# A change to a kernel

A Trainium2 kernel in raw Bass. Each change is traced through the code before it is run; then its result is given, and at the end why.

## The inputs

From the reference program:

~~~python
D_MODEL = 1024
BATCH = 1
SEQ = 512
DEPTH = 1
N_MIXERS = 2
N_HYENA_LAYERS = (DEPTH + N_MIXERS - 1) // N_MIXERS
N_NA_LAYERS = DEPTH // N_MIXERS
GRID_W = 64
RMS_EPS = 1e-6
HY_SHORT_CONV = 3
HY_EMB_DIM = 33
HY_N_BANDS = (HY_EMB_DIM - 1) // 2
HY_FILTER_WIDTH = 64
HY_FAST_DECAY_PCT = 0.3
HY_SLOW_DECAY_PCT = 1.5
HY_DECAY_TARGET = 1e-2
NA_HEADS = 16
NA_HEAD_DIM = D_MODEL // NA_HEADS
NA_KH = 8
NA_KW = 16
FFN_HIDDEN = -(-8 * D_MODEL // (3 * 256)) * 256
DEPTH_2 = 2
CHUNK = 64
N_MEM = 256
A_GROUPS = 4
A_GROUP_DIM = 128
A_WIDTH = A_GROUPS * A_GROUP_DIM
A_BLOCK = 128
FOX_HEADS = 8
FOX_HEAD_DIM = 64
FOX_WIDTH = FOX_HEADS * FOX_HEAD_DIM
Q_BLOCK = 128
POOL_WINDOWS = (2, 4, 8, 16)
POOL_GROUP_DIM = 128
POOL_WIDTH = len(POOL_WINDOWS) * POOL_GROUP_DIM
CONV_WIDTH = 512
CONV_K = 3
MIX_WIDTH = 1024
EVEN_IN = 2 * A_WIDTH + 3 * FOX_WIDTH + FOX_HEADS
ODD_IN = POOL_WIDTH + 3 * CONV_WIDTH
XA_HEADS = 4
XA_HEAD_DIM = 128
XA_WIDTH = XA_HEADS * XA_HEAD_DIM
def setup_inputs(seed=0):
    out = dict(first_inputs(seed))
    for name, value in second_inputs(seed + 1).items():
        if name != "x":
            out[name + "_2"] = value
    return out
def setup_inputs(seed=0):
    import zlib
    import numpy as np
    out = dict(_drawn_inputs(seed))
    spreads = {}
    factors = {'norm_ffn': 2.74,
     'hy_f_b1': 8.0,
     'hy_f_b2': 8.0,
     'hy_f_b3': 8.0,
     'hy_f_freq': 8.0,
     'g_xa_2': 8.0,
     'g_mem_2': 5.503,
     'xa_gq_2': 8.0,
     'xa_gk_2': 8.0,
     'e_g_qn_2': 6.017,
     'e_g_kn_2': 5.236,
     'o_s_pool_2': 2.932}
    for name, (base, spread) in spreads.items():
        noise = np.random.default_rng([zlib.crc32(name.encode()), seed]).standard_normal(out[name].shape)
        drawn = base * np.exp(spread * noise) if base else spread * noise
        out[name] = __import__('jax').numpy.asarray(drawn.astype(out[name].dtype))
    for name, factor in factors.items():
        out[name] = (out[name] * factor).astype(out[name].dtype)
    return out
~~~

## The kernel

This version passes the check below. Parts that the changes do not touch are left out, as marked.

~~~python
import math
from contextlib import ExitStack, contextmanager
import numpy as np
import concourse.bass as bass
from concourse import mybir
P = 128
T = 512
D = 1024
KT = D // P
TT = T // P
FF = -(-(8 * D) // (3 * 256)) * 256
FT = FF // P
# ... lines 13 to 15 left out
BLK_HALVES = (slice(0, HALF_BLK), slice(HALF_BLK, BLK))
EPS = 1e-6
NEG = -1e30
HEADS, HD = 8, 64
# ... lines 20 to 23 left out
PI_BELOW = 3.1415925
NF = 2 * T
HALF = D // 2
# ... lines 27 to 30 left out
PARAM_64 = ["e_g_qn_2", "e_g_kn_2", "hy_f_b1", "hy_f_b2", "hy_f_b3", "hy_f_freq"]
# ... lines 32 to 43 left out
def shape_constants():
# ... lines 45 to 58 left out
    w = f32(2.0 * math.pi) * np.arange(T, dtype=f32) / f32(T)
    bands = np.linspace(1e-4, 15, 16, dtype=f32)
    arg = bands[:, None] * w[None, :]
    feat = np.concatenate([t[None, :], np.cos(arg), -np.sin(arg)]).astype(f32)[:, even_odd]
    n = even_odd.astype(f64)
    ang = math.pi * ((n[:, None] * (2.0 * np.arange(256) + 1.0)[None, :]) % (2 * NF)) / NF
# ... lines 65 to 67 left out
    return {"const_a": a, "const_b": b, "const_feat": feat,
# ... lines 69 to 101 left out
    def __init__(self, sem, step=1):
        self.sem, self.step, self.n, self.i, self.per = sem, step, 0, None, 0
# ... lines 104 to 110 left out
def counted_loop(eng, trips, counts):
    start = {c: c.n for c in counts}
    with eng.Fori(0, trips) as i:
# ... lines 114 to 119 left out
def build(nc, ins, out):
# ... lines 121 to 154 left out
    sq_at = base[0]
    sq = at("sq", [P, T])
    decay_r = at("decay_r", [104, T], F32R, offset=sumsq_at)
    region = base[0]
    def c(name, n, lo=0):
        return ca[:, CA[name] + lo:CA[name] + lo + n]
    def par(name, k=0, rows=P):
        return param[0:rows, COL[name] + k:COL[name] + k + 1]
    ident = c("ident", P)
    def area(start=None):
        pos = [region if start is None else start]
        def put(name, shape, dtype=F32):
            t = at(name, shape, dtype, offset=pos[0])
            pos[0] += -(-4 * int(np.prod(shape[1:])) // 32) * 32
            return t
        return put, pos
    put, _ = area()
    x_tok = put("x_tok", [P, TT, D])
    row_a = put("param_rows_a", [P, P])
    row_b = put("param_rows_b", [P, P])
    put, pos = area()
    x0_at = pos[0]
    x0 = put("x0", [P, KT, T])
    s_t_at = pos[0]
    s_t = put("s_t", [P, KT, T])
    c_hi = at("c_hi", [P, KT, T], F32R, offset=x0_at)
    c_lo = at("c_lo", [P, KT, T], F32R, offset=s_t_at)
    eo_at = pos[0]
    e_hi = put("e_hi", [P, TT, HALF], F32R)
    e_lo = put("e_lo", [P, TT, HALF], F32R)
    o_hi = put("o_hi", [P, TT, HALF], F32R)
    o_lo = put("o_lo", [P, TT, HALF], F32R)
    zpad_at = pos[0]
# ... lines 188 to 195 stand in the diff
    prod = late_h("prod", [P, 2, HALF])
    g_pm = at("g_pm", [P, 2, 2, 2, HALF], offset=tmp_at)
    padded, _ = area(tmp_at)
    zbuf = [padded(f"zpad{j}", [P, T + 2]) for j in range(2)]
    tap_abs = tmp[3:5]
    net, _ = area(zpad_at)
    window = [net(f"window{j}", [P, HALF]) for j in range(2)]
    tap0 = net("tap0", [P, HALF])
# ... lines 204 to 212 stand in the diff
    x_again = at("x_again", [P, TT, D], offset=zpad_at)
    y_hi, y_lo, y_raw = [], [], []
    e_hi, e_lo, o_hi, o_lo = [[first, at(f"{name}1", [P, TT, HALF], F32R, offset=a_at + 4 * TT * HALF * i)]
                              for i, (name, first) in enumerate((("e_hi", e_hi), ("e_lo", e_lo), ("o_hi", o_hi), ("o_lo", o_lo)))]
    for half, start in enumerate((eo_at, a_at)):
        y_lo_at = start + 8 * 4 * HALF
        y_hi.append(at(f"y_hi{half}", [P, 8, HALF], F32R, offset=start))
        y_lo.append(at(f"y_lo{half}", [P, 8, HALF], F32R, offset=y_lo_at))
        y_raw.append(at(f"y_raw{half}", [P, 8, HALF], offset=y_lo_at))
    put, _ = area()
    h_hi = put("h_hi", [P, FT, T], F32R)
    h_lo = put("h_lo", [P, FT, T], F32R)
    put, pos = area()
    u_t = put("u_t", [P, 4, T])
    g_tok = put("g_tok", [P, TT, T])
    late, _ = area()
    k_hi = late("k_hi", [P, 4, T], F32R)
    k_lo = late("k_lo", [P, 4, T], F32R)
    q_hi = put("q_hi", [P, 4, T], F32R)
    q_lo = put("q_lo", [P, 4, T], F32R)
    v_at = pos[0]
    v_hi = put("v_hi", [P, TT, PAIRS, 3 * HD], F32R)
    v_lo = put("v_lo", [P, TT, PAIRS, 3 * HD], F32R)
    late, _ = area(v_at)
    q_raw = late("q_raw", [P, TT, T])
    sel_r = put("sel_r", [104, HEADS], F32R)
    ident_r = put("ident_r", [P, P], F32R)
    sel_raw = put("sel_raw", [104, HEADS])
    row_small = put("row_small", [P, P])
    masks = at("masks", [P, 3 * P], F32R, offset=sq_at)
    mask_r, mask_0 = masks[:, 0:2 * P], masks[:, P:3 * P]
    assert pos[0] <= region + MIXED_AT
    put, pos = area(region + MIXED_AT)
# ... lines 246 to 262 left out
    def turned(pt, p, qt, j=None):
        t, qs = pt[qt // 2][p % len(pt[qt // 2])], slice(qt % 2 * P, (qt % 2 + 1) * P)
# ... lines 265 to 270 left out
    put, pos = area()
# ... lines 272 to 291 left out
    put, _ = area()
# ... lines 293 to 297 left out
    put, _ = area(region + MIXED_AT)
# ... lines 299 to 311 left out
    acc_free = sem("acc_free")
# ... lines 313 to 317 left out
    sine_ready = sem("sine_ready")
# ... lines 319 to 325 left out
    y_lo_ready, y_lo_late = sem("y_lo_ready"), sem("y_lo_late")
    pool_step = sem("pool_step")
    sq_ready = sem("sq_ready")
    pe_input = sem("pe_input")
    dve_step = sem("dve_step")
    out_done = sem("out_done")
    in_x = [sem(f"in_x{j}") for j in range(4)]
    in_ident, in_const, in_filter = sem("in_ident"), sem("in_const"), sem("in_filter")
    in_gain, in_param = sem("in_gain"), sem("in_param")
    in_half = [sem(f"in_half{h}") for h in range(2)]
    in_even, in_pool = sem("in_even"), sem("in_pool")
    in_x_again = sem("in_x_again")
    in_mem = [sem(f"in_mem{n}") for n in range(2)]
    g_scaled, raw_scaled = sem("g_scaled"), sem("raw_scaled")
    sums_inverted, probs_scaled = sem("sums_inverted"), sem("probs_scaled")
    values_ready = sem("values_ready")
    DOWN = [(0, 8), (8, 15), (15, 22)]
    assert DOWN[-1][1] == FT
    FOX_BLOCK = 18 + FT + 12 + 11 + 2
    CROSS_BLOCKS = [FOX_BLOCK + 2, FOX_BLOCK + 2 + 8 + FT + 12 + 8 + 4]
    n_blocks = [0]
    block_outs = []
    mark, acc_mark = {}, {}
    def small_inputs(eng):
        r = 8
        for name, n in PARAM_A[1:] + PARAM_B:
            a = ins[name]
            if len(a.shape) > 1:
                a = a.rearrange({2: "a b -> (a b)", 3: "a b c -> (a b c)"}[len(a.shape)])
            dst, r0 = (row_a, r) if r < P else (row_b, r - P)
            eng.dma_start(dst[r0:r0 + n, :], a.rearrange("(r c) -> r c", c=P)).then_inc(in_param, 16)
            r += n
        for name in PARAM_64:
            eng.dma_start(row_b[r - P:r - P + 1, :].rearrange("a (two c) -> a two c", two=2),
# ... lines 360 to 374 stand in the diff
    @block.tensor
    def _(pe):
        lo_seen, acc_freed, aux_freed = Count(w_lo_ready), Count(acc_free), Count(aux_free)
        inputs, squares, scaled = Count(pe_input), Count(sq_ready), Count(probs_scaled)
        n_acc, n_aux, scores = [0], [0], [0]
        def block_done(outs):
            block_outs.append(outs + scores[0] if outs else 0)
            if outs:
                scores[0] = 0
        def open_acc(name=None):
            acc_mark[name] = n_acc[0]
            if n_acc[0] >= 4:
                pe.wait_ge(acc_free, acc_freed.next())
            n_acc[0] += 1
            return acc[:, (n_acc[0] - 1) % 4, :]
        def open_aux(name=None):
            if n_aux[0] >= 4:
                pe.wait_ge(aux_free, aux_freed.next())
            mark[name] = n_aux[0]
            n_aux[0] += 1
            return aux[:, (n_aux[0] - 1) % 4, :]
        def aux_result(name):
            pe.wait_ge(aux_free, mark[name] + 1)
        def operand(k=1):
            pe.wait_ge(pe_input, inputs.next(k))
        def second_half():
            pe.wait_ge(w_lo_ready, lo_seen.next())
        def block_in(k, width, whole=False):
            pe.wait_ge(w_lo_ready, lo_seen.next(2 if whole else 1))
            s = len(block_outs) % 2
            return [w[s][:, 0:k * width].rearrange("p (k c) -> p k c", k=k) for w in (w_hi, w_lo)]
        def exact(o, l_hi, l_lo, r_hi, r_lo, start, stop):
            nc.tensor.matmul(o, l_hi, r_hi, start=start, stop=False)
            nc.tensor.matmul(o, l_hi, r_lo, start=False, stop=False)
# ... lines 409 to 411 left out
        def wide_block(r_hi, r_lo, kt=KT, outs=2, between=None, wait_from=KT, n=T, rows=P, name=None,
                       inside=None, each=None, low_from=KT):
            wh, wl = block_in(kt, rows * outs, whole=kt * rows * outs <= HALF_BLK)
            for o in range(outs):
                bank = open_acc((name, o))
                for k in range(kt):
# ... lines 418 to 425 left out
                    if o == 0 and k * rows * outs == HALF_BLK:
                        second_half()
                    cs = slice(o * rows, (o + 1) * rows)
                    last = exact(bank[0:rows, 0:n], wh[:, k, cs], wl[:, k, cs], r_hi[:, k, 0:n], r_lo[:, k, 0:n],
# ... lines 430 to 434 left out
        def token_blocks(l_hi, l_lo, tiles, name=None, between=None, inside=None):
            banks = []
            for b in range(2):
                wh, wl = block_in(4, 512)
                for t in range(tiles):
# ... lines 440 to 443 left out
                    for k in range(4):
                        if t == 0 and k == 2:
                            second_half()
                        ts = slice(t * P, (t + 1) * P)
# ... lines 448 to 454 left out
                if between and b == 0:
                    between()
        def stats(sums=sumsq, wait=True):
            if wait:
                pe.wait_ge(acc_free, n_acc[0] - 2)
            bank = open_aux("stats")
            nc.tensor.matmul(bank, ones[:, :], sums[:, :], start=True, stop=True).then_inc(aux_ready, 1)
        def stats_columns(*sums):
            bank = open_aux("stats_columns")
            for j, s in enumerate(sums):
                for t in range(TT):
                    last = nc.tensor.matmul(bank[:, TT * j + t:TT * j + t + 1], s[:, t * P:(t + 1) * P], ones[:, 0:1],
                                            start=True, stop=True)
            last.then_inc(aux_ready, 1)
        def transposes(name, parts, in_acc=False):
            bank = open_acc(name) if in_acc else open_aux(name)
            for j, part in enumerate(parts):
                n = part.shape[0]
                last = nc.tensor.transpose(bank[:, j * P:j * P + n], part, ident[0:n, 0:n])
            last.then_inc(acc_ready if in_acc else aux_ready, 1)
        def plain(name, l, r, rows=P, n=T):
            bank = open_aux(name)
            nc.tensor.matmul(bank[0:rows, 0:n], l, r, start=True, stop=True).then_inc(aux_ready, 1)
        def out_projection(r_hi, r_lo, ready=0, after_first=None, low_from=KT):
            for j in range(4):
                wide_block(r_hi, r_lo, wait_from=ready if j == 0 else KT, low_from=low_from if j == 0 else KT)
                if j == 0 and after_first:
                    after_first()
        def memory_transposes(layer):
            pe.wait_ge(in_mem[layer], 16)
            for j in range(4):
                transposes(("mem", layer, j),
                           [mem[:, m, k * P:(k + 1) * P] for k in (2 * j, 2 * j + 1) for m in range(2)])
# ... lines 488 to 494 stand in the diff
        def x_transposes(k):
            if k % 2 == 0:
                pe.wait_ge(in_x[k // 2], 16)
            transposes(("x", k), [x_tok[:, t, k * P:(k + 1) * P] for t in range(TT)])
        def parameters():
# ... lines 500 to 520 stand in the diff
            aux_result(("x", KT - 1))
            stats(wait=False)
        for b in range(12):
            between = {0: x_stats, 1: lambda: layer(1)}.get(b)
            each = (lambda k: x_transposes(k + 3) if k + 3 < KT else None) if b == 0 else None
            if b - 1 in TAPS_AFTER:
                between = lambda b=b: taps(*TAPS_AFTER[b - 1])
            wide_block(a_hi, a_lo, between=between, wait_from=0 if b == 0 else KT, each=each)
            if b == 2:
                layer(2)
        def signal(half, in_acc):
            for t in range(TT):
                par, j = t // 2, t % 2
                transposes(("s", half, t), [s_t[:, 4 * half + ct, 256 * j:256 * (j + 1)]
                                            .rearrange("c (n two) -> c two n", two=2)[:, par, :] for ct in range(4)],
                           in_acc=in_acc)
        def tap_norms():
            pe.wait_ge(tap_sum, 2 * TT)
            for j in range(3):
                open_aux(("no norm", j))
            bank = open_aux("norms")
            assert mark["norms"] % 4 == 3
            for h, sums in enumerate((sumsq, sq)):
                for ct in range(4):
                    last = nc.tensor.matmul(bank[:, 4 * h + ct:4 * h + ct + 1], sums[:, ct * P:(ct + 1) * P], ones[:, 0:1],
                                            start=True, stop=True)
            last.then_inc(aux_ready, 4)
        def forward(what, half, f, in_acc, middle=None):
            for par in range(2):
                if par and middle:
                    middle()
                for trig in range(2):
                    name = (what, half, f, 2 * par + trig)
                    if what == "G":
# ... lines 555 to 557 left out
                    bank = open_acc(name) if in_acc else open_aux(name)
                    cs = slice(256 * trig + P * f, 256 * trig + P * (f + 1))
                    for n in (2 * par, 2 * par + 1):
                        last = exact(bank, fwd_hi[:, n, cs], fwd_lo[:, n, cs], r_hi[:, n, :], r_lo[:, n, :],
                                     n == 2 * par, n == 2 * par + 1)
                    last.then_inc(acc_ready if in_acc else aux_ready, 1)
        def inverse(half, in_acc):
            banks = [open_acc(("y", half, ct)) if in_acc else open_aux(("y", half, ct)) for ct in range(4)]
            for j in range(2):
# ... lines 567 to 570 left out
                for ct in range(4):
                    cs = slice(ct * P, (ct + 1) * P)
                    for odd in range(2):
                        ns = slice(256 * odd, 256 * (odd + 1))
# ... lines 575 to 610 left out
        def swiglu(last=False):
# ... lines 612 to 619 left out
            for pair in range(4):
                banks = []
                for k0, k1 in DOWN:
                    wh, wl = block_in(k1 - k0, 256)
                    for o in range(2):
                        if k0 == 0:
                            banks.append(open_acc())
                        cs = slice(o * P, (o + 1) * P)
# ... lines 628 to 651 left out
        def even_roots():
            operand()
            for first in (40, 44):
                bank = open_aux("roots")
# ... lines 656 to 659 left out
        def gmlp(g):
            bank = open_aux(("gmlp", g))
# ... lines 662 to 676 left out
        bank = open_acc("f")
        open_acc("f spare")
# ... lines 679 to 692 left out
        def mixed_values(p):
# ... lines 694 to 696 left out
            bank = open_aux(("O", p))
            for i in range(2):
                hi, lo = [pt[i][p % len(pt[i])] for pt in (pt_hi, pt_lo)]
                kts = 2 + 2 * i
                for kt in range(kts):
                    qs = slice(P if kt == kts - 1 else 0, 2 * P)
                    out_cs = slice(2 * P * i + qs.start, 2 * P * (i + 1))
                    for j in range(2):
                        cs = slice(HD * j, HD * j + P)
# ... lines 706 to 708 left out
        for what, p, qt in FOX_PE:
            n = P * (qt + 1)
            if what == "S":
# ... lines 712 to 714 left out
                for l, r in ((q_hi, k_hi), (q_hi, k_lo), (q_lo, k_hi)):
                    for j in range(2):
                        rows = slice(HD * j, HD * (j + 1))
                        nc.tensor.matmul(banks[j][:, 0:n], l[rows, p, qt * P:(qt + 1) * P], r[rows, p, 0:n],
                                         start=l is q_hi and r is k_hi, stop=False)
                for j in range(2):
                    h, rows = 2 * p + j, slice(HD * j, HD * j + 40)
                    nc.tensor.matmul(banks[j][:, 0:n], sel_r[rows, h:h + 1].to_broadcast([40, P]), decay_r[rows, 0:n],
# ... lines 723 to 730 left out
                    transposes(("T", p, qt, 0), tiles[0] + tiles[1])
                else:
                    for j in range(2):
                        transposes(("T", p, qt, j), tiles[j])
# ... lines 735 to 737 left out
        banks = [open_acc(("mixed", o)) for o in range(2)]
        for o in range(2):
            cs = slice(o * P, (o + 1) * P)
# ... lines 741 to 749 left out
        for o in range(2):
            cs, k = slice(o * P, (o + 1) * P), KT - 1
# ... lines 752 to 756 left out
        def cross(layer):
# ... lines 758 to 761 left out
            def query_columns(first):
                bank = open_aux("query_columns")
# ... lines 764 to 773 left out
            def scores_of(h, parts=(0, 1)):
                acc_result((("query", layer, h // 2), h % 2))
                for j in parts:
                    bank = open_acc(("cross", layer, h, j))
                    scores[0] += 1
                    for e in range(2):
                        qs = slice((2 * j + e) * P, (2 * j + e + 1) * P)
# ... lines 781 to 788 left out
            def mix(h):
# ... lines 790 to 792 left out
                hs = slice(h * P, (h + 1) * P)
                bank = open_aux(("mixed", layer, h))
# ... lines 795 to 807 left out
            value_banks = [open_aux(("value", layer, m)) for m in range(2)]
            def values(b):
                wh, wl = block_in(4, 512)
                for m in range(2):
                    ms = slice(m * P, (m + 1) * P)
# ... lines 813 to 836 left out
            def crossed(k, outs):
                aux_result(("mixed", layer, k))
                for o in outs:
                    cs = slice(o * P, (o + 1) * P)
# ... lines 841 to 858 left out
        def pool_products(gs):
            for g in gs:
                operand()
                plain(("pool", g), w_pool[:, g, :], pooled[g][:, :])
# ... lines 863 to 873 left out
    def _(dve):
        V = nc.vector
# ... lines 876 to 889 left out
        def step(ins):
            signal_with(ins, steps)
            settle()
# ... lines 893 to 903 left out
        def free_acc(ins, again=False):
# ... lines 905 to 907 left out
        def take_aux():
            settle()
            dve.wait_ge(aux_ready, aux_done.next())
            n_aux[0] += 1
            return aux[:, (n_aux[0] - 1) % 4, :]
        def free_aux(ins, again=False):
# ... lines 914 to 916 left out
        def inverse_root(dst, src, n, scratch, psum, eps):
# ... lines 918 to 923 left out
            yield from newton(dst, half, t)
        def newton(dst, half, t):
            step(V.tensor_scalar(dst.bitcast(I32), half.bitcast(I32), -0.5, float(0x5F3759DF - (1 << 22) - (1 << 31)),
                                 ALU.mult, ALU.add))
            for n_step in range(3):
                step(V.tensor_tensor(t, dst, dst, ALU.mult))
                step(V.tensor_tensor(t, t, half, ALU.mult))
                yield V.scalar_tensor_tensor(dst, t, 1.5, dst, ALU.subtract, ALU.mult)
        def root(dst, src, n, scratch, psum=True, last=step, eps=EPS):
            for j, ins in enumerate(inverse_root(dst, src, n, scratch, psum, eps)):
                (last if j == 2 else step)(ins)
        NEWTON = (tmp[2][:, :], tmp[3][:, :])
        def stats():
            root(rstd[:, :], take_aux(), D, NEWTON)
# ... lines 938 to 946 left out
                ins = V.tensor_copy(sumsq[:, :], bank)
            else:
                ins = V.tensor_tensor(sumsq[:, :], sumsq[:, :], bank, ALU.add)
            free_acc(ins, again=True)
        def add_square(k, sums, square, last=None):
            last = last or (for_pe if k == KT - 1 else step)
            if k == 0:
                last(V.tensor_copy(sums[:, :], square[:, :]))
            else:
                last(V.tensor_tensor(sums[:, :], sums[:, :], square[:, :], ALU.add))
        def residual(next_gain, after_second=None):
            add = lambda k, bank: V.tensor_tensor(x[:, k, :], x[:, k, :], bank, ALU.add)
            normed_sum(add, next_gain, after_second)
        def normed_sum(add, next_gain, after_second=None):
            late = []
            for k in range(KT):
                bank = take_acc()
                for_act(add(k, bank))
                settle()
                if late:
                    squares_of(*late.pop())
                operand_low(k, par(*next_gain(k)))
                late.append((k, bank))
                if k == 1 and after_second:
                    squares_of(*late.pop())
                    after_second()
            squares_of(*late.pop())
        step(V.memset(ones[:, :], 1.0))
        free_aux(V.tensor_copy(param[:, 0:8], take_aux()[:, 0:8]), again=True)
        for k in range(KT):
            bank, gain = take_aux(), par("norm_mix", k)
            acted()
            for_pe(V.scalar_tensor_tensor(a_lo[:, k, :], bank, gain, a_hi[:, k, :].bitcast(F32), ALU.mult, ALU.subtract))
# ... lines 980 to 993 stand in the diff
            return param[:, COL["hy_conv_w"] + 24 * i:COL["hy_conv_w"] + 24 * (i + 1)]
        conv_bias = small[:, 104:128]
        step(V.tensor_tensor(conv_bias, conv_weight(0), conv_weight(1), ALU.add))
        step(V.tensor_tensor(conv_bias, conv_bias, conv_weight(2), ALU.add))
        step(V.tensor_tensor(conv_bias, conv_bias, param[:, COL["hy_b_in"]:COL["hy_b_in"] + 24], ALU.mult))
        step(V.tensor_tensor(conv_bias, conv_bias, param[:, COL["hy_conv_b"]:COL["hy_conv_b"] + 24], ALU.add))
        z_formed, pairs_formed = Count(z_ready), Count(eo_formed)
        def normed_z(row, e):
            bank, z = take_acc(), zbuf[e]
            V.tensor_scalar(z[:, 0:T + 2:T + 1], par("hy_b_in", row).to_broadcast([P, 2]), -1.0, None, ALU.mult)
            signal_with(V.tensor_tensor(z[:, 1:T + 1], bank, rstd[:, :], ALU.mult), z_formed)
            return bank
        def convolved(part, ct, e, bank):
            z, row = zbuf[e], part * KT + ct
            acted()
            step(V.scalar_tensor_tensor(bank, z[:, 1:T + 1], par("hy_conv_w", 24 + row), bank, ALU.mult, ALU.add))
            dst = (x0[:, ct, :], s_t[:, ct, :], bank)[part]
            ins = V.scalar_tensor_tensor(dst, z[:, 2:T + 2], par("hy_conv_w", 48 + row), bank, ALU.mult, ALU.add)
            if part == 2:
                step(ins)
                ins = V.tensor_tensor(s_t[:, ct, :], bank, s_t[:, ct, :], ALU.mult)
            free_acc(ins)
        def taps(half, n):
            acted()
            banks = [take_aux() for _ in range(2)]
            V.tensor_tensor(tap0[:, :], banks[0], window[0][:, :], ALU.mult)
            step(V.tensor_tensor(banks[1], banks[1], window[1][:, :], ALU.mult))
            if n == 0:
                step(V.memset(banks[1][0:1, :], 0.0))
            if half:
                dve.wait_ge(eo_ready, 2 * (n + 1))
            spare = 2 if (half, n) == (1, TT - 1) else 0
            aux_done.next(spare)
            aux_read.next(2 + spare)
            n_aux[0] += spare
# ... lines 1029 to 1031 left out
        for b in range(12):
            j, part = b // 3, b % 3
            bank = normed_z(part * KT + 2 * j, 0)
            if b in (1, 2):
                layer_argument(b)
            if b - 1 in TAPS_AFTER:
                taps(*TAPS_AFTER[b - 1])
            convolved(part, 2 * j, 0, bank)
            bank = normed_z(part * KT + 2 * j + 1, 1)
            convolved(part, 2 * j + 1, 1, bank)
# ... lines 1042 to 1058 left out
        def signal(half, in_acc):
            banks = take_four(in_acc)
            for b in (slice(0, 2), slice(2, 4)):
# ... lines 1062 to 1069 left out
        def both(bank):
            return bank.to_broadcast([P, 2, HALF])
# ... lines 1072 to 1108 left out
        def gated(half, ct, in_acc):
            k = 4 * half + ct
            bank = (take_acc() if in_acc else take_aux()).rearrange("p (two n) -> p two n", two=2)
# ... lines 1112 to 1141 left out
        ts = slice(5, 8, 2)
# ... lines 1143 to 1155 left out
        normed_sum(lambda k, bank: V.scalar_tensor_tensor(x[:, k, :], bank, par("hy_b_out", k), x[:, k, :], ALU.add, ALU.add),
# ... lines 1157 to 1173 left out
        def final_residual():
            gains = slice(COL["norm_final"], COL["norm_final"] + KT), slice(COL["g_mix_2"], COL["g_mix_2"] + KT)
# ... lines 1176 to 1192 left out
        free_aux(V.tensor_copy(sums, take_aux()[:, 0:8]), again=True)
# ... lines 1194 to 1196 left out
        for j, ins in enumerate(newton(small[:, 40:48], small[:, 60:68], small[:, 68:76])):
# ... lines 1198 to 1200 left out
        free_aux(V.tensor_copy(rstd[:, :], take_aux()), again=True)
        for i in range(3):
            free_acc(V.tensor_tensor(tmp[i][:, :], take_acc(), rstd[:, :], ALU.mult))
        rms1 = take_aux()
        for k in range(KT):
            ins = V.scalar_tensor_tensor(x[:, k, :], x[:, k, :], par("norm_final", k), rms1, ALU.mult, ALU.mult)
        free_aux(ins)
        free_acc(V.tensor_tensor(tmp[3][:, :], take_acc(), rstd[:, :], ALU.mult))
        free_aux(V.tensor_copy(w_sp[:, :, :].rearrange("p g t -> p (g t)"), take_aux()), again=True)
# ... lines 1210 to 1222 left out
        ins = V.tensor_tensor(gate[:, :], f_bank[0:8, :], rstd[0:8, :], ALU.mult)
# ... lines 1224 to 1238 left out
        def spatial_gate(g):
            bank = take_aux()
            step(V.scalar_tensor_tensor(bank.rearrange("p (n t) -> p n t", n=TT), bank.rearrange("p (n t) -> p n t", n=TT),
                                        par("e_g_v_2", g), bs_bc[:, g:g + 1, :].to_broadcast([P, TT, P]), ALU.mult, ALU.add))
# ... lines 1243 to 1249 left out
        def normalized_heads(raw, first, end):
# ... lines 1251 to 1255 left out
            cs = slice(8 * first, 8 * end)
# ... lines 1257 to 1268 left out
        def heads_low(hi, lo, gain):
            for i in range(PAIRS):
                bank = take_aux()
                acted()
                free_aux(V.scalar_tensor_tensor(lo[:, i, :], bank, gain, hi[:, i, :].bitcast(F32), ALU.mult, ALU.subtract))
        step(V.tensor_scalar(small[:, 1:2], par("e_g_qn_2"), HD ** -0.5, None, ALU.mult))
# ... lines 1275 to 1290 left out
        heads_low(k_hi, k_lo, par("e_g_kn_2"))
# ... lines 1292 to 1325 left out
        def memory(layer):
# ... lines 1327 to 1329 left out
            for j in range(4):
                bank = take_aux()
                acted()
                for e in range(2):
                    k = 2 * j + e
                    ins = V.scalar_tensor_tensor(m_lo[:, k, :], bank[:, e * M:(e + 1) * M], par("g_mem_2", 8 * layer + k),
# ... lines 1336 to 1340 left out
        def cross(layer):
            key_gain, rk, rq = small[:, 1:2], small[:, 32:40], small[:, 96:112]
            step(V.scalar_tensor_tensor(key_gain, par("xa_gq_2", layer), XD ** -0.5, par("xa_gk_2", layer),
# ... lines 1344 to 1361 left out
            for m in range(2):
                bank = take_aux()
                acted()
                ms = slice(m * P, (m + 1) * P)
# ... lines 1366 to 1368 left out
            def columns(first):
                bank = take_aux()
                eps, cs = small[:, 72:76], slice(4 * first, 4 * first + 8)
# ... lines 1372 to 1403 left out
            def turned_low(h):
                for j in range(2):
                    bank = take_aux()
                    acted()
                    js = slice(j * M, (j + 1) * M)
# ... lines 1409 to 1421 left out
            def mixed_low(h):
                bank = take_aux()
# ... lines 1424 to 1431 left out
            value_banks = [take_aux() for _ in range(2)]
# ... lines 1433 to 1457 left out
        for g, w in enumerate((2, 4, 8, 16)):
            free_acc(V.tensor_tensor(zp[0][:, 16:], take_acc(), rstd[:, :], ALU.mult), again=True)
            src = zp[0]
            for s in range(g + 1):
                dst = zp[1 + s % 2]
                d = 1 << s
                step(V.tensor_tensor(dst[:, 16:], src[:, 16:], src[:, 16 - d:16 + T - d], ALU.add))
                src = dst
# ... lines 1466 to 1474 left out
        def gated_conv_out(j):
            for e in range(2):
                i = 2 * j + e
                t0 = tmp[e][:, :]
                step(V.tensor_scalar(t0, xg[e][:, 0:T], par("o_conv_w_2", i), None, ALU.mult))
                for tap in (1, 2):
                    step(V.scalar_tensor_tensor(t0, xg[e][:, tap:tap + T], par("o_conv_w_2", 4 * tap + i), t0,
# ... lines 1482 to 1489 left out
        for j in range(2):
            gated_conv_in(j)
            if j == 0:
                for g in range(4):
                    bank = take_aux()
                    acted()
                    ins = V.scalar_tensor_tensor(yo_lo[:, g, :], bank, par("o_s_pool_2", g), yo_hi[:, g, :].bitcast(F32),
# ... lines 1497 to 1501 left out
        def last_residual():
            def add(k):
                free_acc(V.tensor_tensor(x[:, k, :], x[:, k, :], take_acc(), ALU.add))
            def turned_out(k):
                free_aux(V.tensor_copy(o_tok[:, :, k * P:(k + 1) * P], take_aux().rearrange("p (t c) -> p t c", t=TT)))
# ... lines 1507 to 1516 left out
    def _(act):
        S = nc.scalar
# ... lines 1519 to 1528 left out
                outs = block_outs[b - 2]
                if outs:
                    act.wait_ge(acc_ready, outs_done.next(outs))
                else:
                    act.wait_ge(w_passed, passed.next())
            for half in BLK_HALVES:
                S.activation(w_hi[b % 2][:, half], w_raw[b % 2][:, half], ACT.Copy).then_inc(w_hi_ready, 1)
            n_split[0] += 1
        def result(ins):
            ins.then_inc(act_result, 1)
        def step(ins):
            ins.then_inc(act_step, 1)
            act.wait_ge(act_step, steps.next())
        def given(k=1):
            act.wait_ge(act_input, inputs.next(k))
        def evacuated(k=1):
            act.wait_ge(acc_free, evac.next(k))
        def new_x(k, gain, also=None):
            bank = acc[:, evac.n % 4, :]
            evac.next()
            given()
            result(S.activation(a_hi[:, k, :], x[:, k, :], ACT.Copy, scale=gain))
            if also:
                also(k)
            result(S.activation(bank, x[:, k, :], ACT.Square))
        def residual(gain, blocks=4, per=2, after_second=None):
            for b in range(blocks):
                for k in range(per * b, per * (b + 1)):
                    new_x(k, par(*gain(k)))
                    if k == per * (b + 1) - 1:
                        split_next()
                    if k == 1 and after_second:
                        after_second()
        act.dma_start(ca[:, 0:P], ins["const_a"][:, 0:P]).then_inc(in_ident, 16)
# ... lines 1563 to 1569 stand in the diff
            n = mark[("x", k)]
            act.wait_ge(aux_ready, n + 1)
            if k >= 2:
                act.wait_ge(aux_free, n - 1)
            S.activation(tmp[k % 2][:, :], aux[:, n % 4, :], ACT.Square)
            if k == 0:
                act.wait_ge(aux_free, n)
            result(S.activation(a_hi[:, k, :], aux[:, n % 4, :], ACT.Copy, scale=par("norm_mix", k)))
        split_next()
# ... lines 1579 to 1585 stand in the diff
            result(ins_)
        def even_odd_hi(half, n):
            S.activation(e_hi[half][:, n, :], eo[:, 0, n, :], ACT.Copy)
            S.activation(o_hi[half][:, n, :], eo[:, 1, n, :], ACT.Copy).then_inc(eo_hi_ready, 1)
        def tap_halves(half, n):
            last = mark[("taps", half, n, 1)]
            act.wait_ge(eo_formed, TT * half + n + 1)
            if (half, n) != (0, 0):
                act.wait_ge(tap_sum, TT * half + n)
            S.activation(tap_abs[0][:, :], tap0[:, :], ACT.Abs)
            S.activation(tap_abs[1][:, :], aux[:, last % 4, :], ACT.Abs)                .then_inc(aux_free, 4 if (half, n) == (1, TT - 1) else 2)
            if half == 0:
                even_odd_hi(0, n)
            if (half, n) == (0, TT - 1):
                half_inputs(act, 1)
        for b in range(12):
            j, part = b // 3, b % 3
            for e in range(2):
                if e:
                    if b == 0:
                        split_next()
                    if b in (1, 2):
                        sine(b)
                    if b - 1 in TAPS_AFTER:
                        tap_halves(*TAPS_AFTER[b - 1])
                row = part * KT + 2 * j + e
                act.wait_ge(z_ready, 2 * b + e + 1)
                evac.next()
                result(S.activation(acc[:, (2 * b + e) % 4, :], zbuf[e][:, 0:T], ACT.Identity,
                                    bias=small[:, 104 + row:105 + row], scale=par("hy_conv_w", row)))
            if 0 < b < 11:
                split_next()
            if b in TAPS_AFTER:
                windows(*TAPS_AFTER[b])
        def banks_of(name):
            if name in acc_mark:
                act.wait_ge(acc_ready, acc_mark[name] + 1)
                return acc
            act.wait_ge(aux_ready, mark[name] + 1)
            return aux
        def freed(name):
            if name in acc_mark:
                act.wait_ge(acc_free, acc_mark[name] + 1)
            else:
                act.wait_ge(aux_free, mark[name] + 1)
        def signal(half):
            for part in range(2):
                banks = banks_of(("s", half, 2 * part + 1))
                if half and part == 0:
                    act.wait_ge(eo_ready, 3 * TT)
                    act.wait_ge(late_eo_ready, TT)
                b = slice(2 * part, 2 * part + 2)
                result(S.activation(s_hi[half][:, b, :], banks[:, b, :], ACT.Copy))
        def skips(half):
            for ct in range(4):
                k = 4 * half + ct
                S.activation(s_t[:, k, :], s_t[:, k, :], ACT.Copy, scale=par("hy_skip", k))
        def odd_copy(what, half, f):
# ... lines 1644 to 1652 stand in the diff
            given()
            for odd in range(2):
                if odd:
                    freed(("S", half, f, 3))
                ts = slice(4 * odd + f, 4 * odd + 4, 2)
                S.activation(y_hi[half][:, ts, :], y_raw[half][:, ts, :], ACT.Copy).then_inc(y_hi_ready, 1)
        def gated_high(half, ct):
            freed(("y", half, ct))
            k = 4 * half + ct
            ins_ = S.activation(c_hi[:, k, :], s_t[:, k, :], ACT.Copy)
            result(ins_) if half == 0 else ins_.then_inc(c_hi_ready, 1)
        signal(0)
        even_odd_hi(1, 0)
        even_odd_hi(1, 1)
        odd_copy("G", 0, 0)
        act.wait_ge(aux_ready, mark["norms"] + 1)
        S.activation(small[:, 32:40], aux[:, mark["norms"] % 4, 0:8], ACT.Copy).then_inc(aux_free, 4)
        even_odd_hi(1, 2)
        even_odd_hi(1, 3)
        skips(0)
        freed(("G", 0, 0, 3))
        signal(1)
        odd_copy("S", 0, 0)
        split_next()
        filter_copy(0, 1, True)
        skips(1)
        spectrum_high(0, 0)
        act.wait_ge(g_summed, 1)
        odd_copy("S", 0, 1)
        act.dma_start(x_again[:, :, :], ins["x"][0].rearrange("(t p) d -> p t d", p=P)).then_inc(in_x_again, 16)
        filter_copy(1, 0, False)
        act.wait_ge(g_summed, 2)
        odd_copy("S", 1, 0)
        spectrum_high(0, 1)
# ... lines 1687 to 1697 left out
        for half in range(2):
# ... lines 1699 to 1704 left out
        def hidden_pair(first):
# ... lines 1706 to 1710 left out
            for j in range(2):
# ... lines 1712 to 1714 left out
                given()
# ... lines 1716 to 1728 left out
        def final_square(k):
            S.activation(tmp[k % 2][:, :], x[:, k, :], ACT.Square, scale=par("norm_final", k))
        swiglu(lambda k: new_x(k, small[:, 80 + k:81 + k], also=final_square))
        for dst, src in ((w_sp[:, :, :], ins["e_w_s_2"][0].rearrange("g t s -> t g s")),
# ... lines 1733 to 1736 left out
            act.dma_start(dst, src).then_inc(in_even, 16)
# ... lines 1738 to 1758 left out
        given()
# ... lines 1760 to 1765 left out
        given()
# ... lines 1767 to 1798 left out
        heads_high("k", k_hi, par("e_g_kn_2"))
# ... lines 1800 to 1809 left out
        for what, p, qt in FOX_PE + [("O", PAIRS - 1, 0)]:
            n = P * (qt + 1)
            if what == "S":
                given()
# ... lines 1814 to 1830 left out
        def memory(layer):
# ... lines 1832 to 1836 left out
            for j in range(4):
                n = mark[("mem", layer, j)]
                act.wait_ge(aux_ready, n + 1)
                for e in range(2):
                    k = 2 * j + e
                    ins_ = S.activation(m_hi[:, k, :], aux[:, n % 4, e * M:(e + 1) * M], ACT.Copy,
                                        scale=par("g_mem_2", 8 * layer + k))
# ... lines 1844 to 1846 left out
        def cross(layer):
# ... lines 1848 to 1859 left out
            def exponentials(h, parts=(0, 1)):
                for j in parts:
                    given()
# ... lines 1863 to 1918 left out
        swiglu(lambda k: new_x(k, par("g_mix_2", 8 + k)))
# ... lines 1920 to 1923 left out
        for j in range(2):
# ... lines 1925 to 1927 left out
            if j == 0:
                for g in range(4):
                    n = mark[("pool", g)]
                    act.wait_ge(aux_ready, n + 1)
                    result(S.activation(yo_hi[:, g, :], aux[:, n % 4, :], ACT.Copy, scale=par("o_s_pool_2", g)))
# ... lines 1933 to 1944 left out
    def _(pool):
# ... lines 1946 to 1953 left out
        def add_taps(half, n):
            pool.wait_ge(aux_free, mark[("taps", half, n, 1)] + 1)
# ... lines 1956 to 1978 left out
        def spectrum_low(half, f):
            for odd in range(1 if (half, f) == (1, 1) else 2):
                ts = slice(4 * odd + f, 4 * odd + 4, 2)
# ... lines 1982 to 2042 left out
    def _(sp):
        lo_seen = Count(w_lo_ready)
        def load(src, k):
# ... lines 2046 to 2050 left out
            dst = w_raw[s][:, 0:k * src.shape[-1]].rearrange("p (k c) -> p k c", k=k) if k > 1 else w_raw[s][:, :]
            sp.dma_start(dst, src).then_inc(raw_ready[s], 16)
            n_blocks[0] += 1
        def rows(w):
            return w.rearrange("(k p) c -> p k c", p=P)
        def wide(w, c0, width=256, k0=0, k1=KT):
            load(rows(w)[:, k0:k1, c0:c0 + width], k1 - k0)
# ... lines 2058 to 2060 left out
        def swiglu(gate, up, down):
# ... lines 2062 to 2064 left out
            with counted_loop(sp, FT // 2 - 1, {lo_seen: 4}) as i:
                for w in (gate, up):
                    load(rows(w)[:, :, bass.ds(i * 256 + 256, 256)], KT)
# ... lines 2068 to 2087 left out
        for j in range(4):
            for part in range(3):
                if (j, part) > (0, 1):
                    wide(ins["hy_w_in"][0], part * D + 256 * j)
# ... lines 2092 to 2110 left out
        for j in range(2):
            for part in (1, 3, 2):
                wide(w, 512 * part + 256 * j)
# ... lines 2114 to 2124 left out
def kernel(**inputs):
# ... lines 2126 to 2130 left out
    arrays, ins = {}, {}
    given = {n: _np.ascontiguousarray(a) for n, a in inputs.items() if not n.startswith("na_")}
    for name, a in {**given, **shape_constants()}.items():
        arrays[f"in_{name}"] = a
        ins[name] = nc.dram_tensor(f"in_{name}", a.shape, _mybir.dt.from_np(a.dtype), kind="ExternalInput").ap()
# ... lines 2136 to 2139 left out
~~~

## The check

Each version is built for the chip and then run in the instruction-level simulator with its race detector on. The run must end, and the outputs must be finite and agree with the reference within bounds. A version can fail by a data race, a semaphore race, a deadlock, NaN or inf, wrong values, a read of memory that it has not written, or a refusal by the build. The simulator fills memory that was never written with NaN and refuses most reads of bytes that still belong to an earlier tile.

## Change 1, to the kernel above

~~~diff
--- before.py
+++ after.py
@@ -188,8 +188,8 @@
     s_hi = put("s_hi", [P, TT, HALF], F32R)
     s_lo = put("s_lo", [P, TT, HALF], F32R)
     h3_at = pos[0]
-    h3 = put("h3", [64, T])
-    f_wout = put("f_wout", [64, 2, HALF])
+    h3 = put("h3", [P, T])
+    f_wout = put("f_wout", [P, HALF])
     decay = put("decay", [P, 2, HALF])
     late_h, _ = area(h3_at)
     odd_part = late_h("odd_part", [P, 2, HALF])
@@ -204,9 +204,9 @@
     feat = net("feat", [33, T])
     fw1 = net("fw1", [33, 64])
     fw2 = net("fw2", [64, 64])
-    fw3 = net("fw3", [64, 64])
-    hbuf = net("hbuf", [64, T])
-    kbuf = net("kbuf", [64, T])
+    fw3 = net("fw3", [64, P])
+    hbuf = net("hbuf", [P, T])
+    kbuf = net("kbuf", [P, T])
     eo = at("eo", [P, 2, TT, HALF], offset=x_at)
     s_hi = [s_hi, at("s_hi1", [P, TT, HALF], F32R, offset=x_at)]
     s_lo = [s_lo, at("s_lo1", [P, TT, HALF], F32R, offset=x_at + 4 * TT * HALF)]
@@ -360,15 +360,16 @@
                           ins[name].rearrange("a (two c) -> a two c", two=1).to_broadcast([1, 2, 64]))\
                 .then_inc(in_param, 16)
             r += 1
-        for dst, name in ((fw1, "hy_f_w1"), (fw2, "hy_f_w2"), (fw3, "hy_f_w3")):
-            eng.dma_start(dst[:, :], ins[name][0]).then_inc(in_filter, 16)
+        for dst, name in ((fw1[:, :], "hy_f_w1"), (fw2[:, :], "hy_f_w2"),
+                          (fw3[:, 0:64], "hy_f_w3"), (fw3[:, 64:P], "hy_f_w3")):
+            eng.dma_start(dst, ins[name][0]).then_inc(in_filter, 16)
         eng.dma_start(feat[:, :], ins["const_feat"]).then_inc(in_filter, 16)
         eng.dma_start(ca[:, P:NCA], ins["const_a"][:, P:NCA]).then_inc(in_const, 16)
     def half_inputs(eng, half):
         ch = slice(half * HALF, (half + 1) * HALF)
-        eng.dma_start(f_wout[:, :, :], ins["hy_f_wout"][0].rearrange("p (r c) -> p r c", r=2)[:, :, ch])\
-            .then_inc(in_half[half], 16)
         for r in range(2):
+            eng.dma_start(f_wout[64 * r:64 * (r + 1), :], ins["hy_f_wout"][0].rearrange("p (r c) -> p r c", r=2)[:, r, ch])\
+                .then_inc(in_half[half], 16)
             eng.dma_start(decay[:, r, :], ins["hy_decay"][0, r:r + 1, ch].to_broadcast([P, HALF]))\
                 .then_inc(in_half[half], 16)
     block = ctx.enter_context(nc.Block())
@@ -488,7 +489,7 @@
         def layer(j):
             if j:
                 pe.wait_ge(sine_ready, j)
-            plain(("layer", j), (fw1, fw2, fw3)[j][:, :], (hbuf if j else feat)[:, :], rows=64)
+            plain(("layer", j), (fw1, fw2, fw3)[j][:, :], hbuf[0:64, :] if j else feat[:, :], rows=P if j == 2 else 64)
         pe.wait_ge(in_ident, 16)
         pe.wait_ge(in_gain, 16)
         transposes("gain", [row_a[0:8, :]])
@@ -500,21 +501,22 @@
             pe.wait_ge(in_const, 16)
             pe.wait_ge(in_param, 16 * (len(PARAM_A) - 1 + len(PARAM_B) + len(PARAM_64)))
             transposes("param", [row_a[:, :], row_b[0:NCOL - P, :]])
-            pe.wait_ge(in_filter, 16 * 4)
+            pe.wait_ge(in_filter, 16 * 5)
             layer(0)
         for k in range(3):
             x_transposes(k)
         def taps(half, n):
             if n == 0:
                 pe.wait_ge(sine_ready, 3)
-                pe.wait_ge(in_half[half], 48)
+                pe.wait_ge(in_half[half], 64)
             last_taps = (half, n) == (1, TT - 1)
+            banks = [open_aux(("taps", half, n, r)) for r in range(2)]
+            if last_taps:
+                for j in range(2):
+                    open_aux(("spare", j))
             for r in range(2):
-                bank = open_aux(("taps", half, n, r))
-                if last_taps and r:
-                    for j in range(2):
-                        open_aux(("spare", j))
-                nc.tensor.matmul(bank, h3[:, n * P:(n + 1) * P], f_wout[:, r, :], start=True, stop=True)\
+                rows = slice(64 * r, 64 * (r + 1))
+                nc.tensor.matmul(banks[r], h3[rows, n * P:(n + 1) * P], f_wout[rows, :], start=True, stop=True)\
                     .then_inc(aux_ready, 3 if last_taps and r else 1)
         def x_stats():
             parameters()
@@ -980,14 +982,15 @@
             add_square(k, sumsq, tmp[k % 2], last=free_aux)
         free_aux(V.tensor_copy(param[:, :], take_aux()[:, 0:NCOL]), again=True)
         def layer_argument(j):
-            h = take_aux()[0:64, :]
-            step(V.tensor_scalar(h, h, par("hy_f_b%d" % (j + 1), rows=64), par("hy_f_freq", rows=64), ALU.add, ALU.mult))
+            rows = P if j == 2 else 64
+            h, turns = take_aux()[0:rows, :], kbuf[0:rows, :]
+            step(V.tensor_scalar(h, h, par("hy_f_b%d" % (j + 1), rows=rows), par("hy_f_freq", rows=rows), ALU.add, ALU.mult))
             magic = 1.5 * 2.0 ** 23
-            step(V.tensor_scalar(kbuf[:, :], h, 1.0 / (2 * math.pi), magic, ALU.mult, ALU.add))
-            step(V.tensor_scalar(kbuf[:, :], kbuf[:, :], -magic, None, ALU.add))
+            step(V.tensor_scalar(turns, h, 1.0 / (2 * math.pi), magic, ALU.mult, ALU.add))
+            step(V.tensor_scalar(turns, turns, -magic, None, ALU.add))
             for part in TWO_PI:
-                step(V.scalar_tensor_tensor(h, kbuf[:, :], -part, h, ALU.mult, ALU.add))
-            ins = V.tensor_scalar(hbuf[:, :], h, PI_BELOW, -PI_BELOW, ALU.min, ALU.max)
+                step(V.scalar_tensor_tensor(h, turns, -part, h, ALU.mult, ALU.add))
+            ins = V.tensor_scalar(hbuf[0:rows, :], h, PI_BELOW, -PI_BELOW, ALU.min, ALU.max)
             free_aux(ins)
         layer_argument(0)
         def conv_weight(i):
@@ -1563,7 +1566,8 @@
         act.dma_start(row_a[0:8, :], ins["norm_mix"].rearrange("a (r c) -> (a r) c", c=P)).then_inc(in_gain, 16)
         def sine(j):
             act.wait_ge(aux_free, mark[("layer", j)] + 1)
-            S.activation(h3[:, :] if j == 2 else hbuf[:, :], hbuf[:, :], ACT.Sin).then_inc(sine_ready, 1)
+            rows = P if j == 2 else 64
+            S.activation((h3 if j == 2 else hbuf)[0:rows, :], hbuf[0:rows, :], ACT.Sin).then_inc(sine_ready, 1)
         for k in range(KT):
             if k == 2:
                 split_next()
@@ -1579,7 +1583,7 @@
         sine(0)
         def windows(half, n):
             if n == 0:
-                act.wait_ge(in_half[half], 48)
+                act.wait_ge(in_half[half], 64)
                 step(S.activation(decay[:, :, :], decay[:, :, :], ACT.Abs))
             for r in range(2):
                 ins_ = S.activation(window[r][:, :], decay[:, r, :], ACT.Exp, scale=c("negt", 1, n))
@@ -1644,9 +1648,9 @@
             banks = banks_of((what, half, f, 3))
             result(S.activation(odd_part[:, :, :], banks[:, 2:4, :], ACT.Copy))
         def filter_copy(half, f, in_acc):
-            given()
             banks = banks_of(("G", half, f, 1))
             S.activation(g_pm[:, f, 0, :, :], banks[:, 0:2, :], ACT.Copy).then_inc(acc_free if in_acc else aux_free, 2)
+            given()
             banks = banks_of(("G", half, f, 3))
             S.activation(odd_part[:, :, :], banks[:, 2:4, :], ACT.Copy).then_inc(acc_free if in_acc else aux_free, 2)
         def spectrum_high(half, f):
~~~

### Trace

1. The hunks in order.
- Tiles: `h3` becomes [128, 512], and `f_wout` goes from [64, 2, 512] to [128, 512]. `decay` follows them and moves down.
- Net area: `fw3` becomes [64, 128]; `hbuf` and `kbuf` become [128, 512].
- DMAs: `fw3` is filled by two transfers, so `in_filter` gets five. `f_wout` is filled by two, so `in_half` gets four.
- PE layer: the right operand is `hbuf[0:64, :]`, and layer 2 writes 128 rows.
- PE: the wait before `layer(0)` is 80 and the one in `taps` is 64. Both tap banks, and the spares on the last call, are opened before either matmul. Matmul r uses partitions 64r to 64r+63.
- DVE: `layer_argument(2)` covers 128 rows.
- ACT: `sine(2)` covers 128 rows, and the `windows` wait becomes 64.
- ACT `filter_copy`: `given()` moves behind the first copy into `g_pm` and its increment of 2.

2. Space and overlays. From `h3_at`, `h3` takes 0..2048, `f_wout` 2048..4096 and `decay` 4096..8192. The old end was 10240. `odd_part` covers 0..4096 and `prod` 4096..8192. The net area takes 4096 + 2048 + 2048 + 256 + 256 + 512 + 2048 + 2048 = 13312 bytes. `s_hi` and `s_lo` span 16384 from the same start, so the net area still ends below `h3_at`.

3. Could `odd_part` land on `f_wout` while taps read it? Its first printed writer is `odd_copy("G", 0, 0)`. It comes after `tap_halves(1, 3)`, which waits for `eo_formed` of 8, and that needs both tap matmuls. `prod` now covers only `decay`, whose last readers are the windows consumed by those same taps. Closed by the `eo_formed` wait.

4. DMA counts. `in_filter` gets w1, w2, w3, w3 and feat: 5 × 16 = 80, which PE awaits. Each `in_half[h]` gets two loads for r = 0 and two for r = 1, so 64, and both PE and ACT await 64. Only full totals are used, which is what the Trainium skill's DMA page requires when transfers share a semaphore. The second half's loads follow the `eo_formed` wait for (0, 3), so PE is done with the old `f_wout` and DVE with the old windows. Both waits agree with the increments.

5. Who writes the upper 64 partitions? `fw3` has columns 0:64 and 64:128 from the same matrix, so layer 2 gives out[m] = out[m+64]. K is 64 on both operands: `fw3[:, :]` and `hbuf[0:64, :]`. Layer 0 keeps K = 33 from `feat`. PSUM rows 64..127 are written by `rows=P if j == 2`. `turns` is written over 128 rows before it is read, then `hbuf`, then `h3`. Nothing reads `hbuf[64:]` earlier.

6. Do biases and frequency exist on partitions 64..127? `PARAM_64` rows are loaded with `.to_broadcast([1, 2, 64])`, giving two copies in a 128-wide row. Transposing `row_b` gives a 128-high column, and the DVE copy takes `param[:, :]`. So `hy_f_b3` and `hy_f_freq` are right in the upper half. The wider rows hold a duplicate of the sine result.

7. Tap matmuls. For r = 1 the operands are `h3[64:128, n*P:(n+1)*P]` and `f_wout[64:128, :]`, both starting at partition 64. The output is 128 × 512 fp32, one bank. The tensor engine page allows row groups at 0/32/64/96, taken from operand starts. Different row tiles may run together. Could they meet in one bank? `banks[0]` and `banks[1]` are consecutive indices modulo 4, hence different. Each has `start=True, stop=True`, so no group shares bits. Matmuls complete in program order per that page, so `aux_ready` order stays sound.

8. Does opening early deadlock? Let the last r0 be index n. The four opens need `aux_free` of n-3, n-2, n-1 and n. The largest value, n, means banks 0..n-1 are freed, and none of these is the new r0 or r1. The earlier taps (1, 2) are freed by `tap_halves(1, 2)`, which needs their own matmuls and DVE work and the `tap_sum` of the taps before them. On a middle call the two waits are n-3 and n-2, again on older banks. Marks keep the order r0, r1, spare, spare, so DVE's `aux_done.next(spare)` and ACT's `mark[...]` index the same banks. The final increments are 1 + 3 = 4 ready and 4 free. No cycle.

9. The moved `given()`. Does the first copy overwrite a `g_pm` slice still in use? For (0, 1) it writes `g_pm[:, 1, 0]`, bytes 8192..12288 past `tmp_at`, which includes `tap_abs[1]` if the `tmp` tiles lie consecutively. ACT has already waited for norms, and PE issued norms only after `tap_sum` reached `2 * TT`, so the tap sums are over. For (1, 0) it writes `g_pm[:, 0, 0]`, used with S(0, 0). ACT ran `spectrum_high(0, 0)` earlier, with its `given()` and `freed(("S", 0, 0, 3))`, so those products have ended. `spectrum_high(0, 1)` is likewise printed before the left-out place of (1, 1).

10. Does the second copy still protect `odd_part`? `given()` stands directly before the wait for the ("G", ..., 3) banks and the write of `odd_part`. The number of `given()` calls and their order on ACT do not change. So the previous S reader is still awaited, and the counter values match.

11. Can the earlier +2 on `acc_free` or `aux_free` stand in for a free that DVE still owes? That would matter if the group before G in the same bank space were unfreed: G's first two banks need only its first two predecessors freed. An early +2 could then let PE open the third bank too soon. For (0, 1) in acc and (1, 0) in aux, the preceding group is fixed by PE lines 575 to 610, left out. If the predecessor is G(0, 0), `freed(("G", 0, 0, 3))` before `signal(1)` covers it; if it is S(0, 0), `freed(("S", 0, 0, 3))` covers (1, 0). If S or s(1) lies directly before G(0, 1) in acc, nothing printed covers it. The deciding lines are not printed, so this stays a risk and not a finding.

12. Weighing. The 128-row filter path has a writer for every byte, matching counts and legal row tiles. The `filter_copy` move keeps `g_pm` and `odd_part` ordered through earlier waits. The riskiest new access is the early `g_pm[:, f, 0]` copy with its +2. `spectrum_high(0, 0)` with `freed(("S", half, f, 3))` closes its data side for the reused slice; its bank-count side rests on unseen group order. No failure follows from the printed lines, so the forecast is a pass, with a data race as the residual risk.

Verdict before the run: it passes the check (chance of passing: 77 in 100).

### Result

The version failed with a semaphore race.

~~~text
SemaphoreRace: Activation (I-10212) increments semaphore 107:acc_free from 32 to 34 and is not ordered after DVE (I-7686)'s wait for it >= 32, which can be met by DVE (I-7683) (incremented it to 32) and also by this update: on hardware the wait may pass after either.
~~~

## Trying a fix

Activation I-10212 takes `acc_free` from 32 to 34. Of the printed increments of 2 on it, the one that fits is the first copy of `filter_copy(0, 1, True)`. DVE I-7683 raised the count to 32 and DVE I-7686 waits for >= 32. With `given()` moved behind that copy, Activation waits only for PE's banks before adding 2, so the increment is ordered neither after DVE's wait nor after the increment it counts. Step 11 raised this as a risk and left it open. The repair can put the increment, not all the copying, behind `given()`. Copying bank 0 early and bank 1 with the +2 afterwards does so. One +4 on the last copy could starve a wait in left-out lines. The function also serves `aux_free`, so that call is mended too.

~~~diff
--- before.py
+++ after.py
@@ -1650,6 +1650,7 @@
         def filter_copy(half, f, in_acc):
             banks = banks_of(("G", half, f, 1))
-            S.activation(g_pm[:, f, 0, :, :], banks[:, 0:2, :], ACT.Copy).then_inc(acc_free if in_acc else aux_free, 2)
+            S.activation(g_pm[:, f, 0, 0, :], banks[:, 0, :], ACT.Copy)
             given()
+            S.activation(g_pm[:, f, 0, 1, :], banks[:, 1, :], ACT.Copy).then_inc(acc_free if in_acc else aux_free, 2)
             banks = banks_of(("G", half, f, 3))
             S.activation(odd_part[:, :, :], banks[:, 2:4, :], ACT.Copy).then_inc(acc_free if in_acc else aux_free, 2)
~~~

The +2 again follows `given()`, as in the passing kernel, while one copy still runs ahead of it. Totals stay at 2 and 2, and the waits required before the increment are the same, so no new cycle arises. The bank 0 copy precedes the bank 1 copy on one in-order engine, so the later increment covers it. The remaining risk is the early write of `g_pm[:, f, 0, 0, :]`, whose old readers in left-out lines may be unordered with it. Chance of passing: 79 in 100.

The patched version passed the check.

The pass confirms that the reported race is gone once the first +2 stands behind `given()`; the patched version was not run on a chip. The patch cures the fault and keeps bank 0's copy early, but bank 1's copy loses that overlap. In `filter_copy(1, 0, False)` the same delay may be more order than needed: no run reported a fault there. That one +4 "could starve a wait in left-out lines" is a guess, and was not tried.

## Why change 1 failed

The rule comes from the message: a wait on a counter must not be satisfiable by an increment ordered neither after that wait nor after the increments it counts. DVE was awaiting its own free; the printed `take_aux` begins with `settle()`, so the wait is likely of that kind. Before the change, `given()` held ACT until a DVE `act_input` signal that likely followed it. PE's banks give no such order: by `open_acc`, opens 32 and 33 (from 0) need only 29 and 30 frees, so an early +2 could supply the count that DVE still owed.

On a chip an early +2 would release DVE before its own result is complete; the Trainium skill's VectorE page measures stale same-engine reads without a semaphore. PE could also take a third bank early. Chip harm is therefore possible (not run); the left-out lines decide how often.

The trace in hindsight. Step 11 went wrong. It asked whether the +2 could "stand in for a free that DVE still owes", the right question, but looked only at PE's bank opening and then called it "a risk and not a finding". It never listed DVE as a waiter on `acc_free`, though DVE's `free_acc` calls (body left out) evidently increment it and `take_aux` begins with `settle()`. Step 12 then let the data order through `spectrum_high(0, 0)` support a pass, which says nothing about counter values.

In the printed ACT order before `filter_copy(0, 1, True)` come `signal(1)`, `odd_copy("S", 0, 0)` and `split_next()`. None of the printed calls shows a wait for the latest DVE free in acc. Removing `given()` from in front of an increment of 2 on a shared counter was thus the suspect edit.

Step 10 is right that `given()` counts are unchanged, but it tested only `odd_part`, not what the wait did for the increment before it.

To carry over. When a wait is moved behind an instruction that increments a semaphore shared by two engines, list every waiter on that counter, including an engine waiting for its own increments, and check that the earlier increment cannot supply a value one of them still awaits.
